# A change to a kernel

A Trainium2 kernel in Tile. Each change is traced through the code before it is run; then its result is given, and at the end why.

## The inputs

From the reference program:

~~~python
D_MODEL = 1024
BATCH = 1
SEQ = 512
DEPTH = 2
CHUNK = 64
N_MEM = 256
N_A_LAYERS = DEPTH // 2
N_B_LAYERS = DEPTH - N_A_LAYERS
MAIN_WIDTH = 3 * D_MODEL // 4
MEM_WIDTH = D_MODEL // 4
MIX_WIDTH = MAIN_WIDTH + MEM_WIDTH
HG_HEAD_DIM = 128
HG_HEADS = MAIN_WIDTH // HG_HEAD_DIM
FOX_HEAD_DIM = 64
FOX_HEADS = MAIN_WIDTH // FOX_HEAD_DIM
MEM_HEADS = 4
MEM_HEAD_DIM = MEM_WIDTH // MEM_HEADS
D_FF = 2816
Q_BLOCK = 128
EPS = 1e-6
A_IN_WIDTH = 4 * MAIN_WIDTH + MEM_WIDTH
B_IN_WIDTH = 2 * MAIN_WIDTH + MEM_WIDTH
KV_WIDTH = 2 * MAIN_WIDTH + FOX_HEADS
GRID_W = 64
N_EVEN = (DEPTH + 1) // 2
N_ODD = DEPTH // 2
DA_HEADS = 4
DA_HEAD_DIM = 64
DA_WIDTH = DA_HEADS * 2 * DA_HEAD_DIM
T5_BUCKETS = 32
T5_MAX_DIST = 128
LRU_WIDTH = D_MODEL // 2
LRU_BLOCKS = 8
LRU_BLOCK = LRU_WIDTH // LRU_BLOCKS
CONV_W = 4
CONV_PAD = (2, 1)
LRU_C = 8.0
EVEN_IN = 4 * DA_WIDTH + 2 * LRU_WIDTH
EVEN_MIX = DA_WIDTH + LRU_WIDTH
NA_HEADS = 16
NA_HEAD_DIM = 64
NA_WIN_R = 8
NA_WIN_C = 16
def setup_inputs(seed=0):
    out = dict(first_inputs(seed))
    for name, value in second_inputs(seed + 1).items():
        if name != "x":
            out[name + "_2"] = value
    return out
def setup_inputs(seed=0):
    import zlib
    import numpy as np
    out = dict(_drawn_inputs(seed))
    spreads = {}
    factors = {'ffn1_norm': 4.46,
     'mix_norm': 3.684,
     'mem_norm': 8.0,
     'mem_q_gain': 8.0,
     'mem_k_gain': 8.0,
     'hgrn_o_gain': 5.535,
     'fox_q_gain': 8.0,
     'kv_norm': 8.0,
     'fox_f_bias': 7.115,
     'fox_k_gain': 8.0,
     'ffn2_norm': 5.402,
     'ada_b_2': 3.726,
     'norm_g_2': 7.919,
     'final_g_2': 8.479,
     't5_table_2': 4.631,
     'da_lam_2': 8.0,
     'da_subln_g_2': 8.0,
     'lru_conv_b_2': 6.0,
     'lru_b_a_2': 28.131,
     'lru_b_x_2': 8.0,
     'na_rpb_2': 8.0}
    for name, (base, spread) in spreads.items():
        noise = np.random.default_rng([zlib.crc32(name.encode()), seed]).standard_normal(out[name].shape)
        drawn = base * np.exp(spread * noise) if base else spread * noise
        out[name] = __import__('jax').numpy.asarray(drawn.astype(out[name].dtype))
    for name, factor in factors.items():
        out[name] = (out[name] * factor).astype(out[name].dtype)
    return out
~~~

## The kernel

This version passes the check below. Parts that the changes do not touch are left out, as marked.

~~~python
import math
from contextlib import ExitStack
import numpy as np
import concourse.bass as bass
import concourse.tile as tile
from concourse import mybir
from concourse._compat import with_exitstack
F32 = mybir.dt.float32
F32R = mybir.dt.float32r
BF16 = mybir.dt.bfloat16
I32 = mybir.dt.int32
AF = mybir.ActivationFunctionType
ALU = mybir.AluOpType
AX = mybir.AxisListType
P = 128
S = 512
D = 1024
KT = D // P
NMEM = 256
# ... lines 20 to 26 stand in the diff
NA_W = 624
NA_TAB = 46 * 15
NA_QB = ((0, 1), (0, 1, 2), (1, 2, 3), (2, 3))
NA_PV = (((1, 0, 3), (0, 0, 2), (2, 1, 3), (3, 2, 3)), ((2, 3, 4), (3, 3, 4)))
T5_LEN = 1024
def param_columns():
    cols, at = {}, 0
    for name, n in (
# ... lines 35 to 44 left out
def pack_params(inputs):
    rows = []
    for name, (_, n) in PCOL.items():
# ... lines 48 to 55 left out
        rows.append(a.reshape(n, P))
# ... lines 57 to 64 left out
def constants():
    p = np.arange(P)
    parts = {"ident": np.eye(P)}
    parts["heads64"] = (p[:, None] // 64 == p[None, :] // 64) / 64.0
    t = np.arange(S)
    parts["chunk"] = np.broadcast_to((t % 64 != 0).astype(float), (P, S))
    masks = []
    for lv in LEVELS:
        t2 = p[p % (2 * lv) >= lv]
        m = (p[:, None] // (2 * lv) == t2[None, :] // (2 * lv)) & (p[:, None] % (2 * lv) < lv)
        masks.append(np.tile(m, (1, 4)))
# ... lines 76 to 89 left out
    at, where = 0, {}
# ... lines 91 to 96 left out
def tile_model(ctx: ExitStack, tc: tile.TileContext, A, out, dbg=None):
    nc = tc.nc
    V, SC, G, TE, DMA = nc.vector, nc.scalar, nc.gpsimd, nc.tensor, nc.sync
    cpool = ctx.enter_context(tc.tile_pool(name="cpool", bufs=1))
    xpool = ctx.enter_context(tc.tile_pool(name="xpool", bufs=1))
    hpool = ctx.enter_context(tc.tile_pool(name="hpool", bufs=8))
    wpool = ctx.enter_context(tc.tile_pool(name="wpool", bufs=3))
    spool = ctx.enter_context(tc.tile_pool(name="spool", bufs=2))
    psum = ctx.enter_context(tc.tile_pool(name="psum", bufs=2, space=bass.MemoryType.PSUM))
    dram = ctx.enter_context(tc.tile_pool(name="dram", bufs=1, space=bass.MemoryType.DRAM))
    class Phase:
        def __init__(self, name, slots):
            self.name, self.slots = name, slots
        def __enter__(self):
            self.cm = tc.tile_pool(name=self.name, bufs=self.slots)
            self.pool = self.cm.__enter__()
            return self
        def __exit__(self, *e):
            return self.cm.__exit__(*e)
        def slot(self, name, dt=F32):
            return self.pool.tile([P, S], dt, tag="slot", name=name)
        def tile(self, shape, name, bufs=1, dt=F32):
            return self.pool.tile(shape, dt, tag=name, name=name, bufs=bufs)
    def bank(tag, name):
        return psum.tile([P, S], F32, tag=tag, name=name)
    def const(dst, key, rows=P, cols=slice(None)):
        at, n = CCOL[key]
        DMA.dma_start(dst, A["const"][0:rows, at:at + n][:, cols])
        return dst
    par = cpool.tile([P, NPAR], F32, name="par")
    DMA.dma_start(par, A["params"])
    def pc(name, i=0, n=1):
        at = PCOL[name][0] + i
        return par[:, at:at + n]
    def filled(shape, value, name):
        t = cpool.tile(shape, F32, name=name)
        G.memset(t, value)
        return t
    ident = cpool.tile([P, P], F32, name="ident")
    heads64 = cpool.tile([P, P], F32, name="heads64")
# ... lines 137 to 142 left out
    def split(dst_hi, dst_lo, src):
        SC.activation(dst_hi, src, AF.Copy)
        V.tensor_tensor(dst_lo, src, dst_hi.bitcast(F32), op=ALU.subtract)
    ahead = [0]
    def load_w(src):
        nk, nc_ = src.shape[1], src.shape[2]
        n = nk * nc_
        raw = wpool.tile([P, 1024], F32, tag="wr", name="wr")
        wh = wpool.tile([P, 1024], F32R, tag="wh", name="wh")
        wl = wpool.tile([P, 1024], F32R, tag="wl", name="wl")
        DMA.dma_start(raw[:, 0:n].rearrange("p (k c) -> p k c", k=nk), src)
# ... lines 154 to 164 stand in the diff
        for j, k in enumerate(ks):
            hi, lo = h[k]
            for i, (a, b) in enumerate(((hi, wh), (hi, wl), (lo, wh))):
                TE.matmul(ps, lhsT=a[:, tcols], rhs=b[:, j, :], start=k == first and i == 0, stop=k == last and i == 2)
    def proj(src, tiles, h, evac, tag="mm", n=S, k0=0, after=None, pre=(), steps=None):
        nk = len(h)
        tiles = list(tiles)
        tags = (tag,) if isinstance(tag, str) else tag
        for at in range(0, len(tiles), 2):
            pair = []
            for m in tiles[at:at + 2]:
# ... lines 176 to 184 stand in the diff
            if at == 0 and after is not None:
                after()
            for i, (m, ps, w) in enumerate(pair):
                evac(at + i, ps[:, 0:n])
    def proj_t(src, chunks, h, evac, blocks, tag="mm"):
        n = src.shape[3]
        per = 1024 // n
        groups = [range(k, min(k + per, KT)) for k in range(0, KT, per)]
        for c in chunks:
            w = [load_w(src[c][:, ks[0]:ks[-1] + 1, :]) for ks in groups]
            for b in range(blocks):
                ps = bank(tag, "ps_projt")
                for wj, ks in zip(w, groups):
                    mm3t(ps[:, 0:n], wj, h, ks, slice(b * P, b * P + P), 0, KT - 1)
                evac(c, b, ps[:, 0:n])
    def rsqrt(dst, src, soon=False):
        rows, n = src.shape
        t = spool.tile([P, S], F32, tag="sqh", name="nwt", bufs=3)[0:rows, 0:n]
        SC.activation(dst, src, AF.Abs_reciprocal_sqrt, bias=eps)
        if soon:
            V.scalar_tensor_tensor(t, src, EPS, dst, op0=ALU.add, op1=ALU.mult)
# ... lines 206 to 209 left out
        V.scalar_tensor_tensor(t, src, EPS, t, op0=ALU.add, op1=ALU.mult)
        V.tensor_scalar(t, t, -0.5, 1.5, op0=ALU.mult, op1=ALU.add)
        V.tensor_tensor(dst, dst, t, op=ALU.mult)
    class Rms:
        def __init__(self, tiles, n, last=False):
            self.n, self.last = n, None
            self.acc = acc = spool.tile([P, S], F32, tag="sqacc", name="sqacc", bufs=1)
            for k, t in enumerate(tiles):
                if last and k == len(tiles) - 1:
                    self.last = spool.tile([P, S], F32, tag="sq", name="sq", bufs=2)
                    SC.activation(self.last[:, 0:n], t, AF.Square)
                elif k == 0:
                    SC.activation(acc[:, 0:n], t, AF.Square)
                else:
                    sq = spool.tile([P, S], F32, tag="sq", name="sq", bufs=2)
                    SC.activation(sq[:, 0:n], t, AF.Square)
                    V.tensor_tensor(acc[:, 0:n], acc[:, 0:n], sq[:, 0:n], op=ALU.add)
        def finish(self, b=None):
            n = self.n
            ps = bank("lg", "ps_stat")
            TE.matmul(ps[:, 0:n], lhsT=all_d, rhs=self.acc[:, 0:n], start=True, stop=self.last is None)
            if self.last is not None:
                TE.matmul(ps[:, 0:n], lhsT=all_d, rhs=self.last[:, 0:n], start=False, stop=True)
            self.b = spool.tile([P, S], F32, tag="rb", name="rb", bufs=1) if b is None else b
            rsqrt(self.b[:, 0:n], ps[:, 0:n], soon=True)
# ... lines 235 to 241 left out
    def h_tile():
        return [hpool.tile([P, S], F32R, tag=t, name=t) for t in ("hi", "lo")]
    def gained(tiles, gain, n=S, new=h_tile):
        res = []
        for k, t in enumerate(tiles):
            hi, lo = new()
# ... lines 248 to 251 left out
    def head_rms(src, n=S, per=2):
        r = spool.tile([P, S], F32, tag="sqh", name="sqh", bufs=3)[:, 0:n]
        SC.activation(r, src, AF.Square)
        ps = bank("acc", "ps_head")[:, 0:n]
        TE.matmul(ps, lhsT=heads64 if per == 2 else heads128, rhs=r, start=True, stop=True)
# ... lines 257 to 259 left out
    for k in range(KT):
        x.append(xpool.tile([P, S], F32, tag=f"x{k}", name=f"x{k}"))
    def dump(name, tiles, n=S):
        if dbg and name in dbg:
            for k, t in enumerate(tiles):
                DMA.dma_start(dbg[name][k * P:k * P + P, 0:n], t)
    def ffn(f, l, side=None, rms=None, pre=None):
        wg, wu, wd = (A[f"{f}_w_{n}"][l] for n in ("gate", "up", "down"))
        with Phase(f"{f}_{l}", 24) as ph:
            h = gained(x, lambda k: pc(f + "_norm", 8 * l + k))
            known = rms is not None
            if not known:
                rms = Rms(x, S)
            for part, (t0, nt) in enumerate(FFN_PARTS):
                hid = []
                for m in range(t0, t0 + nt):
                    w_g, w_u = pre if pre and m == 0 else (load_w(wg[m]), load_w(wu[m]))
                    pg, pu = bank("mm", "ps_g"), bank("pt", "ps_u")
                    for ks in ((range(7), range(7, 8)) if m == 0 else (range(8),)):
                        mm3(pg, w_g, h, ks, 0, 7)
                        mm3(pu, w_u, h, ks, 0, 7)
                    if m == 0 and not known:
                        rms.finish()
                    g = ph.tile([P, S], "fg", bufs=2)
                    u = ph.tile([P, S], "fu", bufs=2)
                    V.tensor_tensor(g, pg, rms.b, op=ALU.mult)
                    SC.activation(g, g, AF.Silu)
                    V.tensor_tensor(u, pu, rms.b, op=ALU.mult)
                    V.tensor_tensor(u, g, u, op=ALU.mult)
                    hi = ph.slot("hid_hi", F32R)
                    lo = ph.slot("hid_lo", F32R)
                    split(hi, lo, u)
                    hid.append((hi, lo))
                def evac(m, ps):
                    V.scalar_tensor_tensor(x[m], ps, 0.5, x[m], op0=ALU.mult, op1=ALU.add)
                proj(wd, range(KT), hid, evac, tag=("acc", "lg"), k0=t0)
                if side is not None:
                    side(ph, part)
    def mixed_tile(src):
        hi, lo = h_tile()
        split(hi, lo, src)
        return hi, lo
    def residual(w, mixed):
        def evac(m, ps):
            V.tensor_tensor(x[m], ps, x[m], op=ALU.add)
        proj(w, range(KT), mixed, evac, tag=("acc", "mm"))
    def mem_kv(ph, l, mt, rms):
        if l == 0:
            for k in range(0, KT, 2):
                t = ph.tile([P, S], "memT", bufs=4)
                DMA.dma_start(t.rearrange("p (j n) -> p j n", j=2),
                              A["memT"][k * P:k * P + 2 * P, :].rearrange("(j p) n -> p j n", p=P))
                mt += [t[:, 0:NMEM], t[:, NMEM:S]]
        mh = gained(mt, lambda k: pc("mem_norm", 8 * l + k), NMEM,
                    lambda: [ph.tile([P, NMEM], "mh_" + t, bufs=8, dt=F32R) for t in ("hi", "lo")])
        if l == 0:
            rms.append(Rms(mt, NMEM))
            rms[0].finish(ph.tile([P, NMEM], "mem_rb"))
            rms[0].finish_col()
        r = rms[0]
        km = cpool.tile([P, 2, NMEM], F32, name=f"km{l}")
        vm = cpool.tile([P, 2, 256], F32, name=f"vm{l}")
        def evac_k(m, ps):
            v = ph.tile([P, NMEM], "km_raw", bufs=2)
            V.tensor_tensor(v, ps, r.b, op=ALU.mult)
            V.scalar_tensor_tensor(km[:, m, :], v, pc("mem_k_gain", l), head_rms(v, NMEM), op0=ALU.mult, op1=ALU.mult)
        def evac_v(c, b, ps):
            SC.activation(vm[:, b, :], ps, AF.Identity, scale=r.col[:, b:b + 1])
        proj(A["w_mem_k"][l], range(2), mh, evac_k, n=NMEM)
        proj_t(A["w_mem_v"][l], range(1), mh, evac_v, 2)
        return km, vm
    qgain = {}
    for name, l in (("mem_q_gain", 0), ("mem_q_gain", 1), ("fox_q_gain", 0)):
        t = cpool.tile([P, 1], F32, name=f"{name}{l}_s")
        V.tensor_scalar(t, pc(name, l), 0.125, None, op0=ALU.mult)
        qgain[name, l] = t
    def mem_queries(new, w, t0, h, rms, l):
        res = []
        def evac(m, ps):
            v = new()
            V.tensor_tensor(v, ps, rms.b, op=ALU.mult)
            V.scalar_tensor_tensor(v, v, qgain["mem_q_gain", l], head_rms(v), op0=ALU.mult, op1=ALU.mult)
            res.append(v)
        proj(w, range(t0, t0 + 2), h, evac)
        return res
    def mem_attention(q, kv, new_k, new_p, new_t):
        km, vm = kv
        keys, po = {}, {}
        def logits(hd):
            i, j = hd // 2, hd % 2
            if j == 0:
                kz = new_k().rearrange("p (j n) -> p j n", j=2)
                G.memset(kz, 0.0)
                for jj in range(2):
                    r = slice(64 * jj, 64 * jj + 64)
                    V.tensor_copy(kz[r, jj, :], km[r, i, :])
# ... lines 356 to 360 left out
            for half in range(2):
                pl = bank("lg", "ps_ml")
                p3 = pl.rearrange("p (b n) -> p b n", b=2)
                for b in range(2):
                    t0 = (2 * half + b) * P
                    TE.matmul(p3[:, b, :], lhsT=q[i][:, t0:t0 + P], rhs=kz[:, j, :], start=True, stop=True)
                V.tensor_reduce(mx[:, 2 * half:2 * half + 2], p3, axis=AX.X, op=ALU.max, negate=True)
                pp = new_p().rearrange("p (j n) -> p j n", j=2)
                for b in range(2):
                    t = 2 * half + b
                    SC.activation(pp[:, b, :], p3[:, b, :], AF.Exp, bias=mx[:, t:t + 1], accum_out=sm[:, t:t + 1])
                rs = sm[:, 2 * half:2 * half + 2]
# ... lines 373 to 405 left out
        for first, second in items:
# ... lines 407 to 412 left out
        SC.activation(t, z, AF.Tanh, scale=0.5)
        V.scalar_tensor_tensor(t, t, 1.0, z, op0=ALU.add, op1=ALU.mult)
# ... lines 415 to 419 left out
        SC.activation(e, e, AF.Exp, scale=-1.0)
        V.tensor_scalar(y, e, 2.0, None, op0=ALU.add)
        V.reciprocal(y, y)
        V.tensor_tensor(y, y, e, op=ALU.mult)
        V.tensor_tensor(y2, y, y, op=ALU.mult)
# ... lines 425 to 428 left out
        V.tensor_tensor(s, s, y, op=ALU.mult)
        V.tensor_scalar(s, s, 2.0, None, op0=ALU.mult)
        return s
    def hgrn_mixer(ph):
# ... lines 433 to 438 left out
        V.tensor_tensor(lb, lg, lg, op=ALU.subtract)
        SC.activation(lb, lb, AF.Exp)
        V.reciprocal(lb1, lb)
        V.tensor_tensor(lb, lb, lb1, op=ALU.mult)
        V.tensor_tensor(lb, lb, lb, op=ALU.subtract)
        V.tensor_scalar(lb1, lb, -1.0, 1.0, op0=ALU.mult, op1=ALU.add)
        h = gained(x, lambda k: pc("mix_norm", k))
        rms = Rms(x, S)
        ahead[0] = 200
        def pair(name, bufs):
            return ph.tile([P, 2, S], name, bufs=bufs)
        def inputs(i):
            z, q, v = pair("hz", 2), pair("hq", 2), ph.tile([P, 4, 256], "hv", bufs=2)
            def scaled(dst, by):
                def evac(m, ps):
# ... lines 454 to 457 left out
            first = i == 0
# ... lines 459 to 464 left out
        def gates(i, z, q, v):
# ... lines 466 to 487 left out
            ends = ph.tile([P, 16], "hends", bufs=2)
# ... lines 489 to 563 left out
        def evac_g(m, ps):
# ... lines 565 to 568 left out
            th = tanhs()
# ... lines 570 to 577 left out
    def shared_kv(ph):
# ... lines 579 to 586 left out
        rms = Rms(x, S)
        def evac_k(m, ps):
# ... lines 589 to 595 left out
        bias = ph.tile([P, 12], "fbias")
# ... lines 597 to 608 left out
        V.tensor_scalar(z, z, 0.0, None, op0=ALU.min)
        V.tensor_tensor(z, z, ls, op=ALU.subtract)
# ... lines 611 to 616 left out
        on = ph.tile([12, S], "fon")
# ... lines 618 to 625 left out
    def fox_mixer(ph):
# ... lines 627 to 646 left out
        rms = Rms(x, S)
        def evac_q(m, ps):
# ... lines 649 to 655 left out
        proj(w, range(6), h, evac_q, tag=("mm", "pt"), after=rms.finish)
# ... lines 657 to 662 left out
        def logits(hd):
# ... lines 664 to 668 left out
            for t in range(4):
# ... lines 670 to 678 left out
                pr.append(p)
            return pr
        def values(hd, pr):
            i, j = hd // 2, hd % 2
            if j == 0:
                po[i] = bank("acc", "ps_fo")
            for s in range(4):
                ptr = bank("pt", "ps_ft")
                for t in range(s, 4):
                    TE.transpose(ptr[:, t * P:t * P + P], pr[t][:, s * P:s * P + P], ident)
                pT = ph.tile([P, S], "fpT", bufs=3)
                (V.tensor_copy if s % 2 else SC.copy)(pT[:, s * P:], ptr[:, s * P:])
                TE.matmul(po[i][64 * j:64 * j + 64, s * P:], lhsT=vt[s][:, hd * 64:hd * 64 + 64], rhs=pT[:, s * P:],
                          start=s == 0, stop=s == 3)
            if j == 1:
                o = ph.slot("fo")
                SC.activation(o, po[i], AF.Copy, scale=0.5)
                outs.append(o)
        qm = mem_queries(tiles_of(ph, "fqm", 2), w, 12, h, rms, 1)
        items = [(lambda hd=hd: logits(hd), lambda was, hd=hd: values(hd, was)) for hd in range(12)]
        mem = mem_attention(qm, kvs[1], *(tiles_of(ph, *t) for t in (("fka", 2), ("fqa", 12), ("fpT", 3))))
        for i in range(6):
            first, second = items[2 * i + 1]
            items[2 * i + 1] = (first, lambda was, second=second, i=i: (second(was), proj(w, [6 + i], h, evac_g)))
# ... lines 703 to 705 left out
        residual(A["w_out"][1], finish_mixed(outs + qm))
    mods = [cpool.tile([P, 24], F32, name=f"mod{l}") for l in range(2)]
    gains = [cpool.tile([P, 8], F32, name=f"gain{l}") for l in range(2)]
    shifted = [cpool.tile([P, 2], F32, name=f"shifted{l}") for l in range(2)]
    sh_scr = dram.tile([2, D], F32, name="sh_scr")
    def modulation(l):
        held = []
        def parts(ph, part):
            if part == 0:
                ca = ph.tile([P, D], f"ca{l}")
                DMA.dma_start(ca, A["c_2"].partition_broadcast(P))
                SC.activation(ca, ca, AF.Silu)
                held.append(ca)
            ca = held[0]
            for i in range(8 * part, 8 * part + 8):
                raw = ph.tile([P, D], "adaw", bufs=3)
                DMA.dma_start(raw, A["ada_w_2"][l, i * P:i * P + P, :])
                V.tensor_tensor_reduce(raw, raw, ca, 1.0, 0.0, ALU.mult, ALU.add, mods[l][:, i:i + 1])
            if part == 2:
                V.tensor_tensor(mods[l], mods[l], pc("ada_b_2", 24 * l, 24), op=ALU.add)
                DMA.dma_start(sh_scr[l].rearrange("(k p) -> p k", p=P), mods[l][:, 0:8])
# ... lines 727 to 733 stand in the diff
        def tokens(t):
            return t if view is None else view(t)
        w = [load_w(src[m]) for m in tiles]
        raw = []
        for k in range(KT):
            hi, lo = h_tile()
            SC.activation(ordered(hi), tokens(x[k]), AF.Copy, scale=gs[:, k:k + 1])
            V.scalar_tensor_tensor(ordered(lo), tokens(x[k]), gs[:, k:k + 1], ordered(hi.bitcast(F32)), op0=ALU.mult,
                                   op1=ALU.subtract)
# ... lines 743 to 767 stand in the diff
            t = ph.tile([P, S], "kz", bufs=4)
            r = slice(64 * j, 64 * j + 64)
            G.memset(t[64 - 64 * j:128 - 64 * j, :], 0.0)
            copy(t[r, :], src[r, :])
            pair.append(t)
        return pair
    nlam, subg = (cpool.tile([P, 1], F32, name=n) for n in ("nlam", "subg"))
    sp_p, sp_n = (cpool.tile([P, 8], F32, name=n) for n in ("sp_p", "sp_n"))
    t5_scr = dram.tile([4, T5_LEN], F32, name="t5_scr")
    def prepare(ph, part):
        if part:
            if part == 1:
                for l in range(2):
                    sh = ph.tile([P, D], "shb", bufs=1)
                    DMA.dma_start(sh, sh_scr[l].partition_broadcast(P))
                    for j in range(2):
                        t = ph.tile([P, D], "shw", bufs=2)
                        DMA.dma_start(t, A["first_w_t"][l, j])
# ... lines 786 to 791 left out
        ps = bank("lg", "ps_lam")
        TE.matmul(ps[:, 0:2], lhsT=ones, rhs=lam2, start=True, stop=True)
        SC.activation(lam2, ps[:, 0:2], AF.Exp)
        lam_init = 0.8 - 0.6 * math.exp(-0.3 * 0)
        V.tensor_tensor(nlam, lam2[:, 1:2], lam2[:, 0:1], op=ALU.subtract)
        V.tensor_scalar(nlam, nlam, lam_init, None, op0=ALU.subtract)
        V.tensor_scalar(subg, pc("da_subln_g_2"), 1.0 - lam_init, None, op0=ALU.mult)
        for j in range(2):
# ... lines 800 to 802 left out
            TE.matmul(ps[0:4, :], lhsT=pc("t5_table_2", 0, 4)[0:32], rhs=hot[0:32, :], start=True, stop=True)
            row = ph.tile([P, S], "t5row", bufs=2)
            SC.copy(row[0:4, :], ps[0:4, :])
            DMA.dma_start(t5_scr[:, j * S:j * S + S], row[0:4, :])
        sp = ph.tile([P, 8], "sp")
        lam = pc("lru_lambda_2", 0, 8)
        ls = log1p_exp_neg_abs(ph, lam, [P, 8])
        V.tensor_scalar(sp, lam, -1.0, 0.0, op0=ALU.mult, op1=ALU.max)
        V.tensor_tensor(sp, sp, ls, op=ALU.add)
        V.tensor_scalar(sp_p, sp, 8.0, None, op0=ALU.mult)
        V.tensor_scalar(sp_n, sp, -8.0, None, op0=ALU.mult)
    def even_mixer(ph):
        w = A["even_w_in_2"]
        mod = mods[0]
        bd = ph.tile([P, 16, P], "bd")
        G.memset(bd, 0.0)
        for ty, src in enumerate((A["lru_w_a_2"], A["lru_w_x_2"])):
            for r in range(2):
                for half in range(2):
# ... lines 822 to 828 stand in the diff
                G.memset(t[64 - 64 * j:128 - 64 * j, :].bitcast(F32), 0.0)
        def evac_x(m, ps, bias=None):
            if bias is None:
                xb = ph.tile([P, S], "xb")
                SC.copy(xb, ps)
            else:
                xb = ps
                V.tensor_scalar(xb, xb, bias, None, op0=ALU.add)
            t = ph.slot("xc")
            V.tensor_scalar(t, xb, pc("lru_conv_w_2", 8 + m), pc("lru_conv_b_2", m), op0=ALU.mult, op1=ALU.add)
            for tap, d in ((0, -2), (1, -1), (3, 1)):
                lo, hi = max(0, -d), S - max(0, d)
# ... lines 841 to 846 stand in the diff
                    pg = bank("pt" if r else "lg", "ps_lru")
                    TE.matmul(pg, lhsT=bd[:, 8 * ty + 4 * r + m, :], rhs=xc[m], start=True, stop=True)
                    ga = ph.slot("lru_g")
# ... lines 850 to 864 stand in the diff
            for m, r in which:
                SC.activation(th[m, r], th[m, r], AF.Sqrt)
            for m, r in which:
                ga, gx = lru[m, r, 0], lru[m, r, 1]
                V.tensor_tensor(gx, gx, th[m, r], op=ALU.mult)
                rev = slice(None, None, -1 if r else None)
                V.tensor_tensor_scan(th[m, r][:, rev], ga[:, rev], gx[:, rev], 0.0, op0=ALU.mult, op1=ALU.add)
            for m in ms:
                V.tensor_tensor(xc[m], th[m, 0], th[m, 1], op=ALU.add)
        qs, ks, vv = [], [], {}
        def evac_q(m, ps):
            hi, lo = (ph.slot("dq", F32R) for _ in range(2))
            SC.activation(hi, ps, AF.Copy, scale=0.125)
            V.scalar_tensor_tensor(lo, ps, 0.125, hi.bitcast(F32), op0=ALU.mult, op1=ALU.subtract)
            qs.append((hi, lo))
        def evac_k(m, ps):
            t = ph.slot("dk")
            SC.copy(t, ps)
            ks.append(t)
        def evac_v(c, b, ps):
# ... lines 885 to 899 stand in the diff
            wr = ph.tile([P, 896], "t5r", bufs=2)
            DMA.dma_start(wr, bass.AP(tensor=t5_scr.tensor, offset=t5_scr.offset + hd * T5_LEN + 1,
                                      ap=[[1, P], [1, 896]]))
            wt = wr[:, ::-1]
            for j in range(2):
                r = slice(64 * j, 64 * j + 64)
                hi, lo = kz[j]
                split(hi[r, :], lo[r, :], ks[hd][r, :])
            at = []
            for t in range(4):
                mx = spool.tile([P, 2], F32, tag="mx", name="mx")
                sm = spool.tile([P, 2], F32, tag="sm", name="sm")
                pm = []
                for j in range(2):
# ... lines 914 to 916 left out
                    for i, (a, b) in enumerate(((qh, kh), (qh, kl), (ql, kh))):
                        TE.matmul(pl, lhsT=a[:, cols], rhs=b, start=i == 0, stop=i == 2)
                    p = ph.tile([P, S], "dp1", bufs=2) if j else ph.slot("dp0")
                    V.tensor_tensor_reduce(p, pl, wt[:, 384 - t * P:896 - t * P], 1.0, -3.0e38, ALU.add, ALU.max,
                                           mx[:, j:j + 1])
                    pm.append(p)
                V.tensor_scalar(mx, mx, -1.0, None, op0=ALU.mult)
                for j in range(2):
                    SC.activation(pm[j], pm[j], AF.Exp, bias=mx[:, j:j + 1], accum_out=sm[:, j:j + 1])
# ... lines 926 to 929 left out
                at.append(pm[0])
            return at
        def values(hd, at):
            po = bank("acc", "ps_do")
            for s in range(4):
                ptr = bank("pt", "ps_dt")
                for t in range(4):
                    TE.transpose(ptr[:, t * P:t * P + P], at[t][:, s * P:s * P + P], ident)
                pT = ph.tile([P, S], "dpT", bufs=2)
                (V.tensor_copy if s % 2 else SC.copy)(pT, ptr)
                TE.matmul(po, lhsT=vv[hd // 2, s // 2][:, s % 2, (hd % 2) * P:(hd % 2) * P + P], rhs=pT, start=s == 0,
                          stop=s == 3)
            o = ph.slot("do")
            SC.copy(o, po)
            outs.append(o)
        def mixed_slots(src):
            hi, lo = ph.slot("mix_hi", F32R), ph.slot("mix_lo", F32R)
            split(hi, lo, src)
            return hi, lo
        mixed, gs = [None] * 8, []
        def evac_gl(m, ps):
# ... lines 951 to 954 left out
            mixed[4 + m] = mixed_slots(o)
        def evac_ga(m, ps):
            gs.append(ph.slot("dga"))
            silu2(gs[-1], ps)
        def second(hd, was):
            values(hd, was)
            if hd < 2:
                proj(w, range(20 + 2 * hd, 22 + 2 * hd), h, lambda m, ps: evac_gl(2 * hd + m, ps))
                return
            if hd == 3:
                for o in outs:
                    V.scalar_tensor_tensor(o, o, subg, head_rms(o, per=1), op0=ALU.mult, op1=ALU.mult)
            proj(w, range(12 + 2 * hd - 4, 14 + 2 * hd - 4), h, evac_ga)
        staggered([(lambda hd=hd: logits(hd), lambda was, hd=hd: second(hd, was)) for hd in range(4)])
        for m in range(4):
            V.scalar_tensor_tensor(outs[m], gs[m], 0.5, outs[m], op0=ALU.mult, op1=ALU.mult)
            mixed[m] = mixed_slots(outs[m])
        def evac(m, ps):
            V.scalar_tensor_tensor(x[m], ps, mod[:, 16 + m:17 + m], x[m], op0=ALU.mult, op1=ALU.add)
        proj(A["even_w_out_2"], range(KT), mixed, evac, tag=("acc", "mm"))
    def view_rows(t):
        return t.rearrange("p (r c) -> p c r", c=64)
    def odd_mixer(ph):
        w = A["odd_w_in_2"]
        mod = mods[1]
        nam = const(ph.tile([P, CCOL["na"][1]], "nam"), "na")
        view = view_rows
        prs = []
        for i in range(2):
            row = []
            for qb, (c0, n) in enumerate(NA_COLS):
                s0, s1 = (c0 * 8) // P, -(-(c0 + n) * 8 // P)
                t = ph.tile([P, (s1 - s0) * P], f"nap{i}_{qb}")
                G.memset(t, 0.0)
                row.append((t, s0, c0 * 8 - s0 * P))
            prs.append(row)
        raws = []
        for i in range(2):
            t = ph.tile([P, 465], f"nraw{i}")
            G.memset(t[:, 0:7], 0.0)
            raws.append(t)
        vv = {}
        def evac_v(c, b, ps):
            if b % 2 == 0:
                vv[c, b // 2] = ph.slot("nv").rearrange("p (b n) -> p b n", b=2)
            SC.copy(vv[c, b // 2][:, b % 2, :], ps)
        def logits(hd, q, kz):
            raw = raws[hd % 2]
            src = A["rpb"]
            DMA.dma_start(raw[:, 7:465], bass.AP(tensor=src.tensor, offset=src.offset + hd * NA_TAB,
                                                 ap=[[15, 16], [1, 8], [1, 458]]))
            near = raw[:, ::-1].rearrange("p (k d) -> p k d", d=15)[:, :, 0:8]
            bias = ph.tile([P, NA_W], "nbias", bufs=2)
            for (at, qb) in zip(NA_OFF, (0, 1, 3)):
                n = NA_COLS[qb][1]
                k0 = 8 if qb == 0 else 0
                b3, m3 = (t[:, at:at + 8 * n].rearrange("p (k d) -> p k d", d=8) for t in (bias, nam))
                G.tensor_tensor(b3, near[:, k0:k0 + n, :], m3, op=ALU.add)
# ... lines 1013 to 1015 left out
            for qb, (c0, n) in enumerate(NA_COLS):
# ... lines 1017 to 1019 left out
                TE.matmul(pl[:, 0:n], lhsT=q[:, qb * P:qb * P + P], rhs=kz[:, c0 * 8:c0 * 8 + n], start=True, stop=True)
                p = t[:, off:off + n]
                at = NA_OFF[(0, 1, 1, 2)[qb]]
                V.tensor_tensor_reduce(p, pl[:, 0:n], bias[:, at:at + n], 1.0, -3.0e38, ALU.add, ALU.max,
                                       mx[:, qb:qb + 1])
                ps_.append(p)
            V.tensor_scalar(mx, mx, -1.0, None, op0=ALU.mult)
            for qb, p in enumerate(ps_):
                SC.activation(p, p, AF.Exp, bias=mx[:, qb:qb + 1], accum_out=sm[:, qb:qb + 1])
            V.reciprocal(sm, sm)
            for qb, p in enumerate(ps_):
                V.tensor_scalar(p, p, sm[:, qb:qb + 1], None, op0=ALU.mult)
        def values(hd, po):
            pT = []
            for s in range(4):
                ptr = bank("pt", "ps_nt")
                qbs = NA_QB[s]
                for qb in qbs:
                    t, s0, _ = prs[hd % 2][qb]
                    TE.transpose(ptr[:, qb * P:qb * P + P], t[:, (s - s0) * P:(s - s0 + 1) * P], ident)
# ... lines 1040 to 1042 left out
                pT.append(d)
            r = slice(64 * (hd % 2), 64 * (hd % 2) + 64)
            for group in NA_PV:
                for g, (s, lo, hi) in enumerate(group):
                    TE.matmul(po[r, lo * P:hi * P],
                              lhsT=vv[hd // 4, s // 2][:, s % 2, (hd % 4) * 64:(hd % 4) * 64 + 64],
                              rhs=pT[s][:, lo * P:hi * P], start=g == 0, stop=g == len(group) - 1)
        outs, po, late = [], {}, []
        qs, kz, gs = {}, {}, {}
        def first_q(m, ps, bias):
            t = ph.tile([P, S], "nq", bufs=3)
            V.tensor_scalar(t, ps, bias, 0.125, op0=ALU.add, op1=ALU.mult)
            qs[m] = t
        def inputs(i2):
            def evac_q(m, ps):
                t = ph.tile([P, S], "nq", bufs=3)
                SC.activation(t, ps, AF.Copy, scale=0.125)
                qs[2 * i2 + m] = t
            def evac_k(m, ps):
# ... lines 1062 to 1068 stand in the diff
                inputs(i // 2)
            logits(hd, qs[i], kz[i][hd % 2])
        def evac_g(i, ps):
            t = ph.tile([P, S], "ng", bufs=2)
            silu2(t, ps)
            V.scalar_tensor_tensor(outs[i], t, 0.5, outs[i], op0=ALU.mult, op1=ALU.mult)
        def second(hd, _):
            i = hd // 2
            if hd % 2 == 0:
                po[i] = bank("acc", "ps_no")
            values(hd, po[i])
            if hd % 2 == 1:
                o = ph.slot("no")
# ... lines 1082 to 1088 stand in the diff
        mixed = []
        for o in outs:
            hi, lo = h_tile()
            split(view_rows(hi), view_rows(lo), o.rearrange("p (c r) -> p c r", r=8))
            mixed.append((hi, lo))
        def evac(m, ps, cols=slice(None)):
            V.scalar_tensor_tensor(x[m][:, cols], ps, mod[:, 16 + m:17 + m], x[m][:, cols], op0=ALU.mult, op1=ALU.add)
        w = A["odd_w_out_2"]
        proj(w, range(KT - 2), mixed, evac, tag=("acc", "mm"))
        pre = [load_w(w[m]) for m in (KT - 2, KT - 1)]
        acc = ph.slot("acc_y")
        for k in range(KT - 2):
            if k == 0:
                SC.activation(acc, x[k], AF.Square)
            else:
                sq = ph.slot("sq_y")
                SC.activation(sq, x[k], AF.Square)
                V.tensor_tensor(acc, acc, sq, op=ALU.add)
        spans = [slice(0, 256), slice(256, 512)]
        rb, last, y = ph.slot("rb_y"), [ph.slot("sq_z") for _ in range(2)], [ph.slot("y") for _ in range(KT)]
        for i, cols in enumerate(spans):
            proj(w, range(KT - 2, KT), [(hi[:, cols], lo[:, cols]) for hi, lo in mixed],
                 lambda m, ps: evac(KT - 2 + m, ps, cols), tag="mm" if i else "acc", n=256, pre=pre)
            ps = bank("lg", "ps_stat")[:, 0:256]
            TE.matmul(ps, lhsT=all_d, rhs=acc[:, cols], start=True, stop=False)
            for m, sq in zip((KT - 2, KT - 1), last):
                SC.activation(sq[:, cols], x[m][:, cols], AF.Square)
                TE.matmul(ps, lhsT=all_d, rhs=sq[:, cols], start=False, stop=m == KT - 1)
            rsqrt(rb[:, cols], ps, soon=True)
        for cols in spans:
            for k in range(KT):
                V.scalar_tensor_tensor(y[k][:, cols], x[k][:, cols], pc("final_g_2", k), rb[:, cols], op0=ALU.mult,
                                       op1=ALU.mult)
                DMA.dma_start(out[k * P:k * P + P, cols], y[k][:, cols])
    mt, mrms, kvs = [], [], []
    def memory(ph, part):
        if part < 2:
            kvs.append(mem_kv(ph, part, mt, mrms))
    def modulations(ph, part):
        for m in mod_parts:
            m(ph, part)
    mod_parts = [modulation(0), modulation(1)]
    pre = [load_w(A["ffn1_w_gate"][0][0])]
    for k in range(KT):
        DMA.dma_start(x[k], A["xT"][k * P:k * P + P, :])
        if k == 1:
            pre.append(load_w(A["ffn1_w_up"][0][0]))
    const(heads64, "heads64")
    const(ident, "ident")
    ffn("ffn1", 0, memory, pre=pre)
    dump("x1", x)
    with Phase("hgrn", 2) as ph:
        hgrn_mixer(ph)
    dump("x2", x)
    ffn("ffn2", 0, modulations)
    dump("x3", x)
    with Phase("kv", 12) as ph:
        rms = shared_kv(ph)
    ffn("ffn1", 1, rms=rms)
    dump("x4", x)
    with Phase("fox", 14) as ph:
        fox_mixer(ph)
    dump("x5", x)
    ffn("ffn2", 1, prepare)
    dump("x6", x)
    with Phase("even", 25) as ph:
        even_mixer(ph)
    dump("x7", x)
    with Phase("odd", 20) as ph:
        odd_mixer(ph)
def pack(w, m=P):
    *lead, k, c = w.shape
    n = len(lead)
    w = w.reshape(*lead, k // P, P, c // m, m)
    return w.transpose(*range(n), n + 2, n + 1, n, n + 3)
def layout(inputs):
    a = {k: np.asarray(v) for k, v in inputs.items()}
    o = {"xT": a["x"][0].T, "memT": a["mem"][0].T, "params": pack_params(a), "const": CONST}
    for f in ("ffn1", "ffn2"):
# ... lines 1168 to 1180 left out
    for n in ("even_w_in_2", "even_w_out_2", "odd_w_in_2", "odd_w_out_2"):
# ... lines 1182 to 1186 left out
    for n in ("lru_w_a_2", "lru_w_x_2"):
# ... lines 1188 to 1205 left out
~~~

## The check

Each version is built for the chip and then run in the instruction-level simulator with its race detector on. The run must end, and the outputs must be finite and agree with the reference within bounds. A version can fail by a data race, a semaphore race, a deadlock, NaN or inf, wrong values, a read of memory that it has not written, or a refusal by the build. The simulator fills memory that was never written with NaN and refuses most reads of bytes that still belong to an earlier tile. Tile gives a tile its slot at its first write; tiles of one tag take their slots in the order in which the code first writes them, while other ready work may be reordered; a deadlock over slots is found when the kernel is built. The race detector takes semaphore waits and drains, with what follows from them, as order. Queue order serves between TensorE's matmuls and transposes, except in the row-tile case below; on another engine it does not order a compute instruction's write after an earlier compute instruction's read, whatever the distance. It also counts as data races, when nothing orders them, two engines on one PSUM bank and 32-partition quadrant, reads included; two matmuls from different row tiles of one tiling mode into one bank and quadrant; and two Pool instructions in which different Q7 cores both read or both write the same 16 partitions, the cores being counted from each operand's start partition. A wait on an engine's compute instruction covers its earlier compute instructions. Most reads of SBUF or PSUM bytes last written under another tensor's name are refused, padding included.

## Change 1, to the kernel above

~~~diff
--- before.py
+++ after.py
@@ -20,7 +20,7 @@
 DFF = 2816
 EPS = 1e-6
 NEG = -1.0e30
-SINGLE = [range(k, k + 1) for k in range(KT)]
+BY_PARTS = [((k,), (0, 1)) for k in range(KT)] + [((k,), (2,)) for k in range(KT)]
 FFN_PARTS = ((0, 8), (8, 8), (16, 6))
 NA_COLS = ((0, 23), (8, 31), (24, 31), (40, 24))
 NA_OFF = (0, 184, 432)
@@ -154,11 +154,12 @@
         with tc.high_priority(ahead[0]):
             split(wh[:, 0:n], wl[:, 0:n], raw[:, 0:n])
         return [t[:, 0:n].rearrange("p (k c) -> p k c", k=nk) for t in (wh, wl)]
-    def mm3(ps, w, h, ks, first, last):
+    def mm3(ps, w, h, ks, first, last, parts=(0, 1, 2)):
         wh, wl = w
         for k in ks:
             hi, lo = h[k]
-            for i, (a, b) in enumerate(((wh, hi), (wl, hi), (wh, lo))):
+            for i in parts:
+                a, b = ((wh, hi), (wl, hi), (wh, lo))[i]
                 TE.matmul(ps, lhsT=a[:, k, :], rhs=b, start=k == first and i == 0, stop=k == last and i == 2)
     def mm3t(ps, w, h, ks, tcols, first, last):
         wh, wl = w
@@ -176,9 +177,9 @@
                 got = pre[len(pair)] if at == 0 and pre else load_w(src[m][:, k0:k0 + nk, :])
                 pair.append((m, bank(tags[at // 2 % len(tags)], "ps_proj"), got))
             if at == 0 and len(pair) == 2:
-                for ks in steps or (range(nk - 1), range(nk - 1, nk)):
+                for step in steps or ((range(nk - 1),), (range(nk - 1, nk),)):
                     for m, ps, w in pair:
-                        mm3(ps[:, 0:n], w, h, ks, 0, nk - 1)
+                        mm3(ps[:, 0:n], w, h, step[0], 0, nk - 1, *step[1:])
             else:
                 for m, ps, w in pair:
                     mm3(ps[:, 0:n], w, h, range(nk), 0, nk - 1)
@@ -727,7 +728,7 @@
                 V.tensor_scalar(gains[l], mods[l][:, 8:16], 1.0, None, op0=ALU.add)
                 V.tensor_tensor(gains[l], gains[l], pc("norm_g_2", 8 * l, 8), op=ALU.mult)
         return parts
-    def modulated(l, src, tiles, evac, slot, view=None):
+    def modulated(l, src, tiles, then, evac, slot, view=None):
         mod, gs = mods[l], gains[l]
         def ordered(t):
             return t if view is None else t.rearrange("p (c r) -> p c r", r=8)
@@ -743,25 +744,23 @@
             raw.append((hi, lo))
         rms = Rms(x, S, last=True)
         pair = [bank("mm", "ps_proj") for _ in w]
-        for k in range(KT):
-            for ps, w2 in zip(pair, w):
-                mm3(ps, w2, raw, (k,), 0, KT - 1)
-            if k == 2:
-                rms.finish()
-        res = []
-        for k in range(KT):
-            t = slot("xn")
-            hi, lo = h_tile()
-            shift = mod[:, k:k + 1]
+        mm3(pair[0], w[0], raw, range(5), 0, KT - 1)
+        rms.finish()
+        mm3(pair[0], w[0], raw, range(5, KT), 0, KT - 1)
+        mm3(pair[1], w[1], raw, range(KT), 0, KT - 1)
+        pre = [load_w(src[m]) for m in then]
+        res = [h_tile() for _ in range(KT)]
+        ts = [slot("xn") for _ in range(KT)]
+        for k, (t, (hi, _)) in enumerate(zip(ts, res)):
             V.scalar_tensor_tensor(ordered(t), tokens(x[k]), gs[:, k:k + 1], tokens(rms.b), op0=ALU.mult, op1=ALU.mult)
-            SC.activation(hi, t, AF.Identity, bias=shift)
-            V.scalar_tensor_tensor(lo, t, shift, hi.bitcast(F32), op0=ALU.add, op1=ALU.subtract)
-            res.append((hi, lo))
+            SC.activation(hi, t, AF.Identity, bias=mod[:, k:k + 1])
+        for k, (t, (hi, lo)) in enumerate(zip(ts, res)):
+            V.scalar_tensor_tensor(lo, t, mod[:, k:k + 1], hi.bitcast(F32), op0=ALU.add, op1=ALU.subtract)
         for j, ps in enumerate(pair):
             t = slot("xn")
             V.tensor_tensor(ordered(t), ordered(ps), tokens(rms.b), op=ALU.mult)
             evac(j, t, shifted[l][:, j:j + 1])
-        return res
+        return res, pre
     def padded_keys(ph, src, copy):
         pair = []
         for j in range(2):
@@ -822,7 +821,7 @@
                     DMA.dma_start(
                         bd[64 * half:64 * half + 64, 8 * ty + 4 * r:8 * ty + 4 * r + 4, 64 * half:64 * half + 64],
                         src[r, half].rearrange("i c d -> c i d"))
-        xc, lru = [], {}
+        xc, lru, th = [], {}, {}
         kz = [[ph.tile([P, S], f"kz{j}{i}", dt=F32R) for i in range(2)] for j in range(2)]
         for j in range(2):
             for t in kz[j]:
@@ -841,6 +840,11 @@
                 V.scalar_tensor_tensor(t[:, lo:hi], xb[:, lo + d:hi + d], pc("lru_conv_w_2", 4 * tap + m), t[:, lo:hi],
                                        op0=ALU.mult, op1=ALU.add)
             xc.append(t)
+        def scales(src):
+            t = ph.tile([P, 8], "sps")
+            V.tensor_copy(t, src)
+            return t
+        sps = [scales(sp_p)]
         def lru_gates(m):
             for r in range(2):
                 for ty in range(2):
@@ -850,15 +854,15 @@
                     SC.activation(ga, pg, AF.Sigmoid, bias=pc("lru_b_a_2" if ty == 0 else "lru_b_x_2", 4 * r + m))
                     lru[m, r, ty] = ga
                 V.tensor_tensor(lru[m, r, 1], lru[m, r, 1], xc[m], op=ALU.mult)
+                tag, n = (("lth", 4), ("lth", 4), ("dp1", 2), ("dpT", 2))[m]
+                th[m, r] = ph.tile([P, S], tag, bufs=n)
+                SC.activation(th[m, r], lru[m, r, 0], AF.Tanh, scale=sps[0][:, 4 * r + m:4 * r + m + 1])
         def lru_scan(ms):
+            sps.append(scales(sp_n))
             which = [(m, r) for m in ms for r in range(2)]
-            th = {}
-            for m, r in which:
-                th[m, r] = ph.tile([P, S], "lth", bufs=4)
-                SC.activation(th[m, r], lru[m, r, 0], AF.Tanh, scale=sp_p[:, 4 * r + m:4 * r + m + 1])
             for m, r in which:
                 ga = lru[m, r, 0]
-                SC.activation(ga, ga, AF.Exp, scale=sp_n[:, 4 * r + m:4 * r + m + 1])
+                SC.activation(ga, ga, AF.Exp, scale=sps[1][:, 4 * r + m:4 * r + m + 1])
                 a2 = ph.tile([P, S], "la2")
                 V.tensor_tensor(a2, ga, ga, op=ALU.mult)
                 V.scalar_tensor_tensor(th[m, r], a2, 1.0, th[m, r], op0=ALU.add, op1=ALU.mult)
@@ -885,15 +889,15 @@
             if b % 2 == 0:
                 vv[c, b // 2] = ph.slot("dv").rearrange("p (b n) -> p b n", b=2)
             SC.copy(vv[c, b // 2][:, b % 2, :], ps)
-        h = modulated(0, w, (16, 17), evac_x, ph.slot)
-        proj(w, range(18, 20), h, lambda m, ps: evac_x(2 + m, ps), tag="acc", steps=SINGLE)
-        for m in range(4):
-            lru_gates(m)
-        proj(w, range(4), h, evac_q)
+        h, pre = modulated(0, w, (16, 17), (18, 19), evac_x, ph.slot)
+        proj(w, range(18, 20), h, lambda m, ps: evac_x(2 + m, ps), tag="acc", steps=BY_PARTS, pre=pre)
+        for i in range(2):
+            proj(w, range(2 * i, 2 * i + 2), h, evac_q, tag=("mm", "acc")[i])
+            lru_gates(2 * i)
+            lru_gates(2 * i + 1)
         proj(w, range(4, 8), h, evac_k)
-        lru_scan(range(2))
+        lru_scan(range(4))
         proj_t(A["even_w_in_2_v"], range(2), h, evac_v, 4)
-        lru_scan(range(2, 4))
         lru_out = xc
         outs = []
         def logits(hd):
@@ -1062,7 +1066,8 @@
                 kz[2 * i2 + m] = padded_keys(ph, ps, V.tensor_copy)
             if i2:
                 proj(w, range(2 * i2, 2 * i2 + 2), h, evac_q)
-            proj(w, range(8 + 2 * i2, 10 + 2 * i2), h, evac_k, tag="mm" if i2 else "acc", steps=None if i2 else SINGLE)
+            proj(w, range(8 + 2 * i2, 10 + 2 * i2), h, evac_k, tag="mm" if i2 else "acc", steps=None if i2 else BY_PARTS,
+                 pre=() if i2 else pre)
         def first(hd):
             i = hd // 2
             if i and i % 2 == 0 and hd % 2 == 0:
@@ -1082,7 +1087,7 @@
                 SC.copy(o, po[i])
                 outs.append(o)
                 proj(w, [24 + i], h, lambda m, ps: evac_g(i, ps))
-        h = modulated(1, w, (0, 1), first_q, ph.slot, view)
+        h, pre = modulated(1, w, (0, 1), (8, 9), first_q, ph.slot, view)
         inputs(0)
         proj_t(A["odd_w_in_2_v"], range(4), h, evac_v, 4)
         staggered([(lambda hd=hd: first(hd), lambda was, hd=hd: second(hd, was)) for hd in range(16)])
~~~

### Trace

1. Inventory, in diff order.
- `SINGLE` becomes `BY_PARTS`: 16 steps, each a tuple of k and a tuple of parts.
- `mm3` gains `parts`; the `start`/`stop` expressions keep i.
- `proj` unpacks `step[0]` and `*step[1:]`; the defaults become one-element tuples.
- `modulated` gains `then`: it preloads two weights (tags wr/wh/wl, 3 slots each), regroups the raw matmuls around `rms.finish()`, holds eight "xn" tiles at once, and returns `res, pre`.
- `even_mixer`: `th` moves to phase scope. `scales` copies `sp_p` and later `sp_n` into [P, 8] tiles of tag "sps".
- `lru_gates` now issues the Tanh into "lth", "dp1" or "dpT"; `lru_scan` loses the Tanh and reads `sps[1]`.
- The even order becomes q pair, gates 0 and 1, q pair, gates 2 and 3, k, then one scan of four.
- `odd_mixer`: `pre` is passed for tiles 8 and 9.

2. `BY_PARTS` accumulation. For tiles 18 and 19, trip 0 is k=0, parts (0,1): `start=k == first and i == 0` is true on the first matmul of each bank. Trip 7 is k=7, parts (0,1), without stop. Trip 8 is k=0, part 2: i is 2, so start is false. Trip 15 is k=7, part 2: stop is true, and it is last. All 24 products occur once in each bank. The two "acc" banks are different, so one start does not clear the other's bits; the Trainium skill's PSUM page limits the clearing to the bank written. Default steps give `mm3(..., range(7), 0, 7)` and then `range(7, 8)`, as before. Lines 459 to 464 are left out, so any `steps` argument there cannot be checked.

3. Raw matmuls in `modulated`. `pair[0]` gets k 0 to 4, then 5 to 7; `pair[1]` gets 0 to 7. Start is at k=0 and stop at k=7 with i=2 in both. `rms.finish()` uses an "lg" bank, so the open "mm" group is untouched.

4. Weight slots. `w` holds two of three. `pre[0]` takes the third; `pre[1]` needs `w[0]` released, which follows the matmuls of `pair[0]`. Those need `raw` and `w[0]` only. Do they depend on `pre`? No: `pre` is first read in the following `proj`. The next load after `pre` waits for `w[1]`, read by `pair[1]`. This closes. Shapes are [P, 8, 128], the same as `src[m][:, 0:8, :]`.

5. `res` slots: `hpool` has 8 "hi" and 8 "lo", all held by `raw`. New hi k waits for the raw matmuls, which need no `res` tile. The lo writes come in a second loop in order k. `ts` needs 8 of 25 slots in even and 8 of 20 in odd, at a time when little else of tag "slot" is held. Each t is fully written through `ordered(t)` before the Identity activation reads it. Closed.

6. `pre` as a closure in odd: `inputs(0)` is called right after `h, pre = modulated(...)`. The later `pre = [load_w(w[m]) ...]` comes after all `inputs` calls, and i2 > 0 passes `()`. Closed.

7. "slot" count in even (`Phase("even", 25)`), by first write in code order:
- xn 0 to 7, all released after the lo writes; two more xn, released after `evac_x` reads them.
- xc 0 to 3: 4 held, since `V.tensor_tensor(xc[m], th[m, 0], th[m, 1], ...)` and later uses still come.
- proj(0,2): `hi, lo = (ph.slot("dq", F32R) for _ in range(2))`, 4 tiles: 8 held.
- gates 0 and 1: r × ty = 4 tiles each, 8 tiles: 16 held.
- proj(2,4): 4 more dq: 20 held.
- gates 2: 4 tiles: 24 held.
- gates 3: `lru[3,0,0]` takes the 25th; `lru[3,0,1]` finds none.

The sum is 4 + 8 + 16 = 28 against 25, so three tiles need a release first.

8. Was that so before too? Before, xc 4 + lru 16 + dq 8 + dk 4 = 32 also exceeded 25. There the 20 tiles of xc and lru fitted first, then five dq. `lru_scan(range(2))` read `sp_p` and `sp_n` straight from `cpool` tiles and needed only gates 0 and 1, "lth" (4) and "la2". The scheduler could move it ahead of the blocked dq, and it freed 8 slots. So the excess alone does not deadlock; the question is who can free a slot now.

9. Releases available with 25 held:
- dq tiles are read by `logits`, which also needs dk, later in the same tag: not free.
- xc tiles carry the recurrent output used through `lru_out`: not free.
- `lru[m, r, 0]` is read by Tanh, then by `SC.activation(ga, ga, AF.Exp, scale=sps[1][...])`, then by the scan.
- `lru[m, r, 1]` is last read by the scan, behind `th` and thus behind that Exp.

Every possible early release therefore passes through a read of `sps[1]`, even for m=0.

10. Can `sps[1]` be written? `t = ph.tile([P, 8], "sps")` uses `def tile(self, shape, name, bufs=1, dt=F32)`: tag "sps", one slot. `sps[0]` is first written by `V.tensor_copy(t, src)` before the gates and takes it. `sps[1]` gets the slot only when `sps[0]` is released, after all its readers: the eight Tanh calls `scale=sps[0][:, 4 * r + m:4 * r + m + 1]` for m 0 to 3 and r 0 and 1. The Tanh for (3,1) reads `lru[3, 1, 0]`, the third tile of gates 3, that is the 27th of tag "slot".

11. The cycle: `lru[3,1,0]` needs slots to be released; a release needs an Exp with `sps[1]`; `sps[1]` needs `sps[0]` released; that needs Tanh (3,1); that needs `lru[3,1,0]`. Could reordering escape? First writes of tag "slot" follow code order, so `lru[3,1,0]` cannot pass `lru[3,0,1]` or the dq tiles. Delaying other work frees nothing. No printed line breaks the cycle.

12. Remaining places. `th` tags: m=0,1 use the 4 "lth", m=2 the 2 "dp1", m=3 the 2 "dpT"; their later users come after the scan, so these tags add no second cycle. Banks: gates use "pt" and "lg", and the q pairs use "mm" and "acc"; each evacuation reads its own bank, and Tile orders the reuse. `sps` content: the copies are of `sp_p` and `sp_n`, written in `prepare`, so values would be right. Odd introduces nothing of this kind.

13. Weighing. The matmul regrouping and the preloads close. The single "sps" slot combined with 28 tiles wanted in 25 slots gives a closed wait that holds on every schedule, and slot deadlocks are found at build, before any simulated race or value. The only reserve is the left-out lines around hgrn. The forecast is a deadlock over slots in `even_mixer`.

Verdict before the run: it deadlocks (chance of passing: 4 in 100).

### Result

The version deadlocked.

~~~text
DeadlockException: Deadlock detected!
Tile sps_15863 (needed by I-15864, InstTensorCopy from kernel.py::845) is waiting for a slot of tag 'sps' (without tag= or offset=, a tile's tag is its name) of pool 'even' (bufs=1); all of that tag's slots are held by sps_15236.
Tile t5r_16454 (needed by I-16455, InstDMACopy from kernel.py::905) is waiting for a slot of tag 't5r' (without tag= or offset=, a tile's tag is its name) of pool 'even' (bufs=2); all of that tag's slots are held by t5r_16161, t5r_16251.
Tile lru_g_15715 (needed by I-15716, InstActivation from kernel.py::854) is waiting for a slot of tag 'slot' of pool 'even' (bufs=25); all of that tag's slots are held by dq_15565, dq_15566, dq_15569, dq_15570, dq_15679, dq_15680, dq_15683, dq_15684, lru_g_15575, lru_g_15579, lru_g_15586, lru_g_15590, lru_g_15597, lru_g_15601, lru_g_15608, lru_g_15612, lru_g_15689, lru_g_15693, lru_g_15700, lru_g_15704, lru_g_15711, xc_15426, xc_15434, xc_15491, xc_15498.
Tile ps_proj_15803 (needed by I-15811, InstMatmult from kernel.py::163) is waiting for a slot of tag 'mm' of pool 'psum' (bufs=2); all of that tag's slots are held by ps_proj_15737, ps_proj_15744.
Tile wh_15932 (needed by I-15935, InstActivation from kernel.py::144) is waiting for a slot of tag 'wh' (without tag= or offset=, a tile's tag is its name) of pool 'wpool' (bufs=3); all of that tag's slots are held by wh_15798, wh_15805, wh_15926.
Tile wr_16376 (needed by I-16379, InstDMACopy from kernel.py::153) is waiting for a slot of tag 'wr' (without tag= or offset=, a tile's tag is its name) of pool 'wpool' (bufs=3); all of that tag's slots are held by wr_15931, wr_16043, wr_16049.
If the tiles on a line above must be live at the same time, raise bufs= for their tag or give some of them another tag.
  line 1207, in kernel: with tile.TileContext(nc) as tc:
~~~

## Trying a fix

Step 11 found this cycle. `sps_15863` waits for `sps_15236`; `lru_g_15715` waits on 25 held slots: 4 xc, 8 dq, 13 lru_g. A repair must fit gates 3 before any scan; issuing the second q pair afterwards needs 4 + 4 + 16 = 24 slots.

~~~diff
--- before.py
+++ after.py
@@ -892,8 +892,8 @@
         h, pre = modulated(0, w, (16, 17), (18, 19), evac_x, ph.slot)
         proj(w, range(18, 20), h, lambda m, ps: evac_x(2 + m, ps), tag="acc", steps=BY_PARTS, pre=pre)
-        for i in range(2):
-            proj(w, range(2 * i, 2 * i + 2), h, evac_q, tag=("mm", "acc")[i])
-            lru_gates(2 * i)
-            lru_gates(2 * i + 1)
+        proj(w, range(2), h, evac_q)
+        for m in range(4):
+            lru_gates(m)
+        proj(w, range(2, 4), h, evac_q, tag="acc")
         proj(w, range(4, 8), h, evac_k)
         lru_scan(range(4))
~~~

All eight Tanh calls now find their inputs within 24 of 25 slots, so `sps[0]` is released and `sps[1]` feeds the Exp calls. The scan then frees 16 slots for the last dq tiles, dk and dv. It needs no PSUM bank, so q and k banks waiting for evacuation cannot block it. The single sps slot still holds the Exp calls behind the Tanh calls. The remaining risk is a race or later slot wait hidden by the build failure. Chance of passing: 87 in 100.

The patched version passed the check.

The pass confirms that 24 tiles up to the gates fit the 25 slots and that the scan can then free some. The patch cures the fault for the check; the patched version was not run on a chip. It gives up placing the second q pair between gates 1 and gates 2. "A repair must fit gates 3 before any scan" is too strong: by the code, `bufs=2` on "sps" would also open the cycle (not run).

## Why change 1 failed

The deciding rule is the check's: a tile gets its slot at its first write, and tiles of one tag are first written in code order. Before the change, the first scan read `sp_p` and `sp_n` from `cpool` tiles and waited for no "sps" slot, so it could free slots for the blocked dq tiles.

On a chip. The build stops while the instructions are being ordered, so no program exists and nothing reaches a chip.

The trace in hindsight. The forecast was right. Steps 7 to 11 decided it, and they hold: 28 tiles wanted in 25 slots, every release behind a read of `sps[1]`, and that tile behind the Tanh of (3,1). The build stops at the 26th tile, as step 7 says.

Step 8 rightly tested the count against the earlier order, where 32 tiles also exceeded 25 but the scan of the first two could release. The patched version keeps the single "sps" slot and passes, which fits step 11: the slot closes a cycle only together with a last Tanh input beyond the pool's slots. Steps 2 and 13 left the hgrn lines open; the build of the patched version found no fault there.

To carry over. When a change stages a shared operand through a one-slot tile that is written again later, count the slots wanted up to the last reader of the old contents. If that reader's own input lies beyond the pool's slots, and every release needs the new contents, the build deadlocks.
